# A change to a kernel

A Trainium2 kernel in raw Bass. Each change is traced through the code before it is run; then its result is given, and at the end why.

## The inputs

From the reference program:

~~~python
D_MODEL = 1024
BATCH = 1
SEQ = 256
DEPTH = 1
GLA_HEADS = 4
GLA_DK = 128
GLA_DV = 256
GLA_RANK = 16
GLA_TAU = 16.0
GLA_CHUNK = 64
MOBA_HEADS = 8
MOBA_DH = 64
MOBA_BLOCK = 256
MOBA_TOPK = 3
MOBA_Q_CHUNK = 16
REL_BUCKETS = 32
REL_MAX_DIST = 128
D_FF = 2816
CONV_W = 3
EPS = 1e-6
N_BRANCHES = 2
NEG_INF = -1e30
GLA_QK_W = GLA_HEADS * GLA_DK
GLA_V_W = GLA_HEADS * GLA_DV
MOBA_W = MOBA_HEADS * MOBA_DH
IN_SPLITS = (GLA_QK_W, GLA_QK_W, GLA_V_W, GLA_V_W, GLA_RANK, MOBA_W, MOBA_W, MOBA_W, N_BRANCHES * D_MODEL)
D_IN = 2 * GLA_QK_W + 2 * GLA_V_W + GLA_RANK + 3 * MOBA_W + N_BRANCHES * D_MODEL
D_MIX = D_MODEL
SB_HEADS = 8
SB_HEAD_DIM = 64
SB_WIDTH = SB_HEADS * SB_HEAD_DIM
POOL_WINDOWS = (2, 4, 8, 16)
POOL_GROUPS = len(POOL_WINDOWS)
POOL_WIDTH = D_MIX - SB_WIDTH
POOL_GROUP_DIM = POOL_WIDTH // POOL_GROUPS
IN_PROJ_COLS = 3 * SB_WIDTH + POOL_WIDTH
Q_BLOCK = 128
N_MEM = 256
MEM_HEADS = 4
MEM_HEAD_DIM = D_MODEL // MEM_HEADS
N_EXPERTS = 32
TOP_K = 4
def setup_inputs(seed=0):
    out = dict(first_inputs(seed))
    for name, value in second_inputs(seed + 1).items():
        if name != "x":
            out[name + "_2"] = value
    for name, value in third_inputs(seed + 2).items():
        if name != "x":
            out[name + "_3"] = value
    return out
def setup_inputs(seed=0):
    import zlib
    import numpy as np
    out = dict(_drawn_inputs(seed))
    spreads = {}
    factors = {'g_mem_q_2': 3.033,
     'b_expert_in_2': 5.637,
     'b_expert_out_2': 5.234,
     'l0_ffn1_norm_3': 3.948,
     'l0_a_q_norm_3': 8.0,
     'l0_a_k_norm_3': 8.0,
     'l0_idx_k_norm_3': 4.017,
     'l0_b_q_norm_3': 6.838,
     'l0_b_k_norm_3': 7.09,
     'l0_b_lq1_3': 3.402,
     'l0_b_lk1_3': 4.471,
     'l0_b_subln_3': 5.632,
     'l0_mem_norm_3': 8.0,
     'l0_mem_src_norm_3': 8.0,
     'l0_mem_q_norm_3': 8.0,
     'l0_mem_k_norm_3': 8.0,
     'l0_ffn2_norm_3': 7.668,
     'l1_ffn1_norm_3': 8.0,
     'l1_mix_norm_3': 8.0,
     'l1_c_q_norm_3': 8.0,
     'l1_c_k_norm_3': 8.0,
     'l1_c_rel_bias_3': 2.872,
     'l1_mem_norm_3': 8.0,
     'l1_mem_src_norm_3': 8.0,
     'l1_mem_q_norm_3': 8.0,
     'l1_mem_k_norm_3': 8.0,
     'l1_ffn2_norm_3': 28.255}
    for name, (base, spread) in spreads.items():
        noise = np.random.default_rng([zlib.crc32(name.encode()), seed]).standard_normal(out[name].shape)
        drawn = base * np.exp(spread * noise) if base else spread * noise
        out[name] = jnp.asarray(drawn.astype(out[name].dtype))
    for name, factor in factors.items():
        out[name] = (out[name] * factor).astype(out[name].dtype)
    return out
~~~

## The kernel

This version passes the check below. Parts that the changes do not touch are left out, as marked.

~~~python
import math
from contextlib import ExitStack
import numpy as np
import concourse.bass as bass
from concourse import mybir
F32 = mybir.dt.float32
ALU = mybir.AluOpType
ACT = mybir.ActivationFunctionType
AX_X = mybir.AxisListType.X
P = 128
T = 256
D = 1024
KT = D // P
CH = 4096
SLOTS = 5
# ... lines 16 to 18 left out
E = 32
LOT = 64
TOP = 4
MORE_LOTS = T * TOP // LOT
TAB = 512
MIX_HEADS, T5_HEADS, BAND_HEADS = 8, 12, 16
def layout(parts):
    at, out = 0, {}
# ... lines 27 to 96 left out
def rows(w):
# ... lines 98 to 159 left out
class Banks:
    def __init__(self, filled, emptied):
        self.filled, self.emptied = filled, emptied
        self.fills, self.of = [0] * 8, {}
    def begin(self, pe, key, bank):
        n = self.fills[bank]
        if n:
            pe.wait_ge(self.emptied[bank], n)
        self.fills[bank] += 1
        self.of[key] = (bank, n)
        return bank
    def skip(self, bank, times):
        self.fills[bank] += times
    def wait_filled(self, eng, key):
        bank, n = self.of[key]
        eng.wait_ge(self.filled[bank], n + 1)
        return bank
    def wait_emptied(self, eng, key):
        bank, n = self.of[key]
        eng.wait_ge(self.emptied[bank], n + 1)
def build(nc, stream, small_d, const_d, onehot_d, x_d, mem2_d, mem3_d, b_down_d, tables_d, out_d):
    n_chunks = stream.shape[0]
    with ExitStack() as ctx:
        def sb(name, cols, parts=P):
            return ctx.enter_context(nc.sbuf_tensor(f"sb_{name}", [parts, cols], F32))
        W = [sb(f"weights{s}", CH) for s in range(SLOTS)]
        X, H, SQ = sb("x", KT * T), sb("h", KT * T), sb("squares", KT * T)
        Q, K, O, R = sb("q", KT * T), sb("k", KT * T), sb("o", KT * T), sb("r", KT * T)
        V = sb("v", 3072)
        A = sb("a", 8192)
        EX, TR = sb("ex", 1024), sb("tr", 1024)
        ST, REV = sb("stats", 64), sb("reversal", P)
        NUMS = ctx.enter_context(nc.sbuf_tensor("sb_numbers", [P, 1 + MORE_LOTS], mybir.dt.int32))
        small, const = sb("small", N_SMALL), sb("const", N_CONST)
        PS = [ctx.enter_context(nc.psum_tensor(f"ps{b}", [P, 512], F32)) for b in range(8)]
        sems = {}
        def sem(name):
            if name not in sems:
                sems[name] = ctx.enter_context(nc.semaphore(name))
            return sems[name]
        banks = Banks([sem(f"bank{b}_filled") for b in range(8)], [sem(f"bank{b}_emptied") for b in range(8)])
        loaded = [sem(f"slot{s}_loaded") for s in range(SLOTS + 1)]
        released = sem("chunks_released")
        def S(name, a=0, b=None):
            lo, hi = SMALL[name]
            return small[:, lo + a:hi if b is None else lo + b]
        def C(name, a=0, b=None):
            lo, hi = CONST[name]
            return const[:, lo + a:hi if b is None else lo + b]
# ... lines 209 to 212 left out
        ident, ones, block64 = C("ident"), C("ones"), C("block64")
        eps6, eps5, eps6_8, eps6_m = (C("eps", i, i + 1) for i in range(4))
        moe_slots = W + [A[:, 0:CH]]
        MOE_FIRST = 35 + 14
        MOE_CHUNKS = 6
        def full(name, src, gain, dst, eps=eps6):
# ... lines 219 to 256 left out
        def half(buf, first, h, lo=0, n=T):
# ... lines 258 to 289 left out
        GLA = dict(EP=A[:, 4096:5120], EN=A[:, 5120:6144], KE=A[:, 6144:7168], KTOK=A[:, 7168:8192],
                   LOGA=SQ[:, 0:1024], T1=SQ[:, 1024:2048], ALR=EX[0:33, 0:T], AT=TR[:, :])
        STATE = [None, R[:, 0:1024], R[:, 1024:2048], A[:, 5120:6144]]
        GATES = A[:, 4096:8192]
        def x_added(eng, name):
            for i in range(4):
                banks.wait_emptied(eng, (name, i))
        def stick(h, kind):
            at = 4096 + (4 * (h % 2) + kind) * 512
            return A[:, at:at + 512]
        POOLED, POOL_B = TR[:, 0:4 * T], EX[:, 0:4 * T]
        LOGIT, LOGIT_B, TOP4 = O[:, 0:72], O[:, 100:136], O[:, 80:96]
        GATE_TOK, GATE_EXP, CHOSEN, PLACE = O[:, 160:224], O[:, 224:288], O[:, 288:352], O[:, 352:416]
# ... lines 303 to 317 stand in the diff
                self.loaded, self.loaded_base, self.freed = loaded, loaded_base, freed
# ... lines 319 to 334 stand in the diff
        SCORE, LEFT, LAM = A[:, 6144:6656], A[:, 6656:7168], A[:, 7168:7296]
        block = ctx.enter_context(nc.Block())
        @block.tensor
        def _(pe):
            chunk = [0]
            pending = [0]
            ring = [0]
            def mm(out, lhsT, rhs, start, stop, skip=False):
                ins = pe.matmul(out, lhsT, rhs, start=start, stop=stop, skip_group_check=skip)
                if pending[0]:
                    pending[0] = 0
                    ins.then_inc(released, 1)
                    return None
                return ins
            def next_chunk():
# ... lines 350 to 352 left out
                if c < MOE_FIRST:
                    slot, nth = c % SLOTS, c // SLOTS
                else:
                    slot = (c - moe_end) % SLOTS
                    nth = (c - moe_end) // SLOTS + loads_before_tail[slot]
                pe.wait_ge(loaded[slot], 16 * (nth + 1))
# ... lines 359 to 365 left out
            def fm(name, src, chunks, pairs=False):
                for c in range(chunks):
                    w = next_chunk()
                    for u in range(2):
                        b = ring_bank((name, 2 * c + u))
                        for m in range(2):
                            col = m * 256 + u * P if pairs else (2 * u + m) * P
# ... lines 373 to 442 left out
            def values(name, a, h, probs, ready):
# ... lines 444 to 446 left out
                base = 64 * (h % 2) if dh == 64 else 0
# ... lines 448 to 587 left out
            down("w_down", tiles(A, FT))
# ... lines 589 to 598 left out
            for i in range(8 + 2):
# ... lines 600 to 604 left out
                if 1 <= i <= 8:
# ... lines 606 to 611 left out
                    mm(PS[b][:, T:2 * T], C("later"), ls[:, T:2 * T], True, True).then_inc(banks.filled[b], 1)
# ... lines 613 to 657 left out
            for i in range(4):
                banks.begin(pe, ("moe", i), 4 + i)
            for m in range(KT):
                mm(PS[4 + m // 2][:, (m % 2) * T:(m % 2 + 1) * T], V[0:E, m * P:(m + 1) * P], GATE_T,
                   m % 2 == 0, False, True)
            assert chunk[0] == MOE_FIRST and not pending[0]
            first_lots.base[:] = banks.fills[0:4]
            first_lots.loaded_base[:] = [sum(1 for c in range(MOE_FIRST) if c % SLOTS == s) for s in range(SLOTS)] + [0]
# ... lines 666 to 735 stand in the diff
                    ins = pe.matmul(PS[0][0:E, 0:2], CHOSEN[:, t * E:(t + 1) * E], ones[:, 0:2], start=t == 0, stop=t == 1)
                ins.then_inc(sem("more_sums"), 1)
                pe.wait_ge(sem("more_steps"), 1)
                pe.matmul(PS[0][0:E, 0:2], C("strict")[0:E, 0:E], MORE[:, 8:10], start=True, stop=True
                          ).then_inc(sem("more_sums"), 1)
                pe.wait_ge(sem("more_steps"), 2)
                pe.matmul(PS[0][:, 0:MORE_LOTS], ones[0:E, :], MORE_E, start=True, stop=True)
                pe.matmul(PS[0][:, MORE_LOTS:2 * MORE_LOTS], ones[0:E, :], MORE_W, start=True, stop=True
                          ).then_inc(sem("more_sums"), 1)
# ... lines 745 to 755 stand in the diff
                swiglu(l, 1)
                sums(f"{l}_nmix")
                norm_done(pe, f"{l}_nmix")
                if l == "l0":
                    fm("l0_q", h, 2)
# ... lines 761 to 834 left out
        def _(act):
            steps = [0]
            def link(ins):
                steps[0] += 1
                ins.then_inc(sem("act_steps"), 1)
                act.wait_ge(sem("act_steps"), steps[0])
# ... lines 841 to 851 left out
            def squares(name, ready):
# ... lines 853 to 859 left out
                for u in range(-(-groups // 2)):
                    g = min(2, groups - 2 * u)
                    b = banks.wait_filled(act, (name, u))
                    act.activation(tile(SQ, 2 * u, g), PS[b][:, 0:g * T], ACT.Sqrt, bias=n["eps"],
                                   scale=n["inv"]).then_inc(banks.emptied[b], 1)
            def exps(slot, b):
                for t in range(2):
                    ins = act.activation(ex(slot)[:, t * T:(t + 1) * T], PS[b][:, t * T:(t + 1) * T], ACT.Exp,
                                         bias=stat("nmax", slot)[:, t:t + 1], accum_out=stat("sum", slot)[:, t:t + 1])
# ... lines 869 to 886 left out
            def copy_out(name, a, h):
                dh = a["dh"]
                base = 64 * (h % 2) if dh == 64 else 0
# ... lines 890 to 918 left out
            def emptied(name, n):
# ... lines 920 to 943 left out
            for u in range(2):
                b = banks.wait_filled(act, ("cum", u))
                act.activation(GLA["EP"][:, u * 512:(u + 1) * 512], PS[b][:, :], ACT.Exp, scale=1 / 16).then_inc(sem("gla_exp"), 1)
                act.activation(GLA["EN"][:, u * 512:(u + 1) * 512], PS[b][:, :], ACT.Exp, scale=-1 / 16).then_inc(banks.emptied[b], 1)
# ... lines 948 to 951 left out
            squares("n_gla", lambda eng: [banks.wait_emptied(eng, ("gla_o", g)) for g in range(4)])
# ... lines 953 to 974 left out
            for i in range(8 + 1):
                if i < 8:
# ... lines 977 to 982 left out
                    act.activation(t1, t1, ACT.Ln, bias=1.0).then_inc(sem("sb_softplus"), 1)
# ... lines 984 to 991 left out
            squares("n_sb", lambda eng: [banks.wait_emptied(eng, ("sb", "out", h_)) for h_ in range(8)])
            squares("n_pool", lambda eng: [banks.wait_emptied(eng, ("w_pool", u)) for u in range(2)])
            memory("b2", "n_memq2", "n_memkv2", 4, 2, False, x_ready("w_out2"))
            squares("n_moe", x_ready("mem2_o"))
            for t in range(2):
                act.wait_ge(sem("router_max"), t + 1)
                act.activation(GATE_EXP[:, t * E:(t + 1) * E], LOGIT[:, t * 36:t * 36 + E], ACT.Exp,
                               bias=ST[:, 20 + t:21 + t]).then_inc(sem("router_exp"), 1)
            for t in range(2):
                for u in range(2):
# ... lines 1002 to 1027 stand in the diff
                swiglu(l, 1, before)
                squares(f"{l}_nmix", x_ready(f"{l}_ffn1_down"))
                copies(f"{l}_q", Q, 4)
                copies(f"{l}_k", K, 4)
                copies_v(f"{l}_v", 2, 1024)
                if l == "l0":
# ... lines 1034 to 1038 left out
                if l == "l0":
                    squares("l0_nik", lambda eng: banks.wait_emptied(eng, "ik"))
# ... lines 1041 to 1049 left out
                    for hh in range(4):
                        for m in range(2):
                            act.wait_ge(sem("diff_max"), 2 * hh + m + 1)
                            b, _ = banks.of[("diff", "logits", hh, m)]
                            if hh:
                                banks.wait_filled(act, ("diff", "turned", hh - 1))
# ... lines 1056 to 1060 left out
                    squares("l0_nsub", lambda eng: [banks.wait_emptied(eng, ("diff", "out", q)) for q in range(4)])
# ... lines 1062 to 1068 left out
        def _(dve):
            steps = [0]
            def link(ins):
                steps[0] += 1
                ins.then_inc(sem("dve_steps"), 1)
                dve.wait_ge(sem("dve_steps"), steps[0])
# ... lines 1075 to 1086 left out
                    ins = dve.scalar_tensor_tensor(out=n["dst"][:, i * T:(i + 1) * T], in0=n["src"][:, i * T:(i + 1) * T],
                                                   scalar=n["gain"](i), in1=tile(SQ, i // n["group"]),
                                                   op0=ALU.mult, op1=ALU.mult)
# ... lines 1090 to 1152 left out
            at = GLA["AT"].rearrange("p (n i) -> p n i", i=P)
# ... lines 1154 to 1158 left out
            for c in range(3):
                for u in range(2):
# ... lines 1161 to 1165 left out
                    for g in range(2):
                        col = (2 * u + g) * T + 64 * c + 63
# ... lines 1168 to 1180 left out
            for name, g in (("branch_a", 0), ("branch_b", 1)):
                for i in range(4):
                    b = banks.wait_filled(dve, (name, i))
                    banks.wait_emptied(dve, ("gates", 4 * g + i))
                    gate = tile(GATES, 8 * g + 2 * i, 2)
# ... lines 1186 to 1193 left out
            for j in range(FT):
# ... lines 1195 to 1197 left out
                for k, s in ((1, 1), (0, 2)):
                    for m in range(2):
                        c = m * FT + j
                        last = dve.scalar_tensor_tensor(out=e[:, m * T + s:(m + 1) * T], in0=PS[b][:, m * T:(m + 1) * T - s],
# ... lines 1202 to 1217 left out
            for i in range(4):
                sh = 1 << i
                dst = bufs[i % 2]
# ... lines 1221 to 1232 left out
            for i in range(8 + 2):
                if i < 8:
# ... lines 1235 to 1239 left out
                    sp = stick(i, 2)
                    link(dve.scalar_tensor_tensor(out=sp, in0=PS[b][:, :], scalar=0.0, in1=t1, op0=ALU.max, op1=ALU.add))
                    dve.tensor_tensor(ls, sp, C("strict"), ALU.mult).then_inc(sem("sb_stay"), 1)
                    dve.tensor_tensor(t1, PS[b][:, :], sp, ALU.subtract).then_inc(banks.emptied[b], 1)
                if 1 <= i <= 8:
# ... lines 1245 to 1248 left out
                    dve.tensor_tensor(d, d, PS[b][:, :], ALU.subtract).then_inc(banks.emptied[b], 1)
# ... lines 1250 to 1252 left out
                    dve.tensor_tensor(stick(hh, 3), stick(hh, 0), C("strict"), ALU.mult).then_inc(sem("sb_w"), 1)
            for u in range(2):
# ... lines 1255 to 1258 left out
                ins.then_inc(banks.emptied[b], 1)
# ... lines 1260 to 1272 left out
            ins.then_inc(banks.emptied[b], 1)
            banks.wait_emptied(dve, "router")
            for t in range(2):
# ... lines 1276 to 1278 left out
                dve.tensor_scalar(ST[:, 20 + t:21 + t], TOP8[:, 0:1], -1.0, None, ALU.mult).then_inc(sem("router_max"), 1)
# ... lines 1280 to 1286 left out
                link(dve.tensor_tensor(g, chosen, GATE_EXP[:, t * E:(t + 1) * E], ALU.mult))
                link(dve.tensor_reduce(ST[:, 26:27], g, AX_X, ALU.add))
                link(dve.reciprocal(ST[:, 27:28], ST[:, 26:27]))
                dve.tensor_scalar(g, g, ST[:, 27:28], None, ALU.mult).then_inc(sem("gates_ready"), 1)
            b = banks.wait_filled(dve, "places")
            link(dve.tensor_tensor(PLACE, PS[b][:, 0:2 * E], CHOSEN, ALU.mult))
            link(dve.tensor_reduce(ST[:, 30:31], PS[b][:, 2 * E:3 * E], AX_X, ALU.max))
            dve.tensor_scalar(PLACE, PLACE, -1.0, None, ALU.add).then_inc(banks.emptied[b], 1)
# ... lines 1295 to 1333 stand in the diff
                dve.wait_ge(sem("more_sums"), 1)
                link_more(dve.memset(m(8, 2), 0.0))
                link_more(dve.tensor_copy(m(0), PS[0][0:E, 0:1]))
                for r in lots:
                    ins = dve.tensor_scalar(m(r), m(0), float(r * LOT), None, ALU.is_gt)
                link_more(ins)
                dve.tensor_reduce(m(8), m(1, len(lots)), AX_X, ALU.add).then_inc(sem("more_steps"), 1)
# ... lines 1341 to 1345 left out
                    link_more(dve.tensor_scalar(MORE_OH[:, (r - 1) * MORE_LOTS:r * MORE_LOTS], C("number")[0:E, 0:MORE_LOTS],
                                           m(3 + r), None, ALU.is_equal))
                oh = lambda r: MORE_OH[:, (r - 1) * MORE_LOTS:r * MORE_LOTS]
                link_more(dve.tensor_scalar(MORE_W, oh(1), float(T - LOT), None, ALU.mult))
                link_more(dve.tensor_copy(MORE_E, oh(1)))
                for r in lots[1:]:
                    link_more(dve.scalar_tensor_tensor(out=MORE_W, in0=oh(r), scalar=float(T - r * LOT), in1=MORE_W,
                                                  op0=ALU.mult, op1=ALU.add))
                    link_more(dve.tensor_tensor(MORE_E, MORE_E, oh(r), ALU.add))
                dve.tensor_scalar(MORE_E, MORE_E, C("row")[0:E, :], None, ALU.mult).then_inc(sem("more_steps"), 1)
                dve.wait_ge(sem("more_sums"), 3)
# ... lines 1357 to 1374 stand in the diff
                swiglu(l, 1)
                norm_out(f"{l}_nmix")
                norm_out(f"{l}_nq")
                norm_out(f"{l}_nk")
                if l == "l0":
# ... lines 1380 to 1382 left out
                dve.wait_ge(sem(f"bias{nb}_loaded"), 32)
                bt = A[:, 0:heads * 512].rearrange("p (h q k) -> p h q k", h=heads, q=2)
                dve.memset(bt[64:128, :, 0, 64:T], NEG).then_inc(sem(f"bias{nb}_masked"), 1)
                dve.memset(bt[0:64, :, 0, P:T], NEG).then_inc(sem(f"bias{nb}_masked"), 1)
                dve.memset(bt[64:128, :, 1, 192:T], NEG).then_inc(sem(f"bias{nb}_masked"), 1)
                if l == "l0":
# ... lines 1389 to 1416 left out
                    dve.tensor_scalar(ATT["dsa"]["mask"], LEFT, -1.0, -NEG, ALU.add, ALU.mult).then_inc(sem("dsa_mask"), 1)
                    dve.tensor_tensor(LAM[:, 0:64], S("lam", 0, 64), S("lam", 64, 128), ALU.mult)
                    link(dve.tensor_tensor(LAM[:, 64:128], S("lam", 128, 192), S("lam", 192, 256), ALU.mult))
                    dve.tensor_reduce(ST[:, 22:24], LAM.rearrange("p (a b) -> p a b", a=2), AX_X, ALU.add).then_inc(sem("lam_sums"), 1)
# ... lines 1421 to 1424 left out
                    for hh in range(4):
                        for m in range(2):
                            b = banks.wait_filled(dve, ("diff", "logits", hh, m))
                            maxima("diff", hh, b, m)
                            dve.tensor_scalar(stat("nmax", m), stat("max", m), -1.0, None, ALU.mult).then_inc(sem("diff_max"), 1)
# ... lines 1430 to 1436 left out
                        dve.tensor_tensor(ex(0), ex(0), ex(1), ALU.add).then_inc(sem("diff_probs"), 1)
# ... lines 1438 to 1440 left out
                    dve.tensor_scalar(O[:, 4 * T:], O[:, 4 * T:], 1.0 - LAMBDA_INIT, None, ALU.mult).then_inc(sem("subln_scaled"), 1)
# ... lines 1442 to 1448 left out
        def _(sp):
            def load(c, slot, dst):
                sp.dma_start(dst, stream[c]).then_inc(loaded[slot], 16)
            for c in range(SLOTS):
                load(c, c, W[c][:, :])
            whole = MOE_FIRST // SLOTS
            with sp.Fori(1, whole) as i:
                for s in range(SLOTS):
                    sp.wait_ge(released, i * SLOTS + (s + 1 - SLOTS))
                    load(i * SLOTS + s, s, W[s][:, :])
# ... lines 1459 to 1488 stand in the diff
                load(tail + s, s, W[s][:, :])
            whole = (n_chunks - tail) // SLOTS
            with sp.Fori(1, whole) as i:
                for s in range(SLOTS):
                    sp.wait_ge(released, i * SLOTS + (tail + s + 1 - SLOTS))
                    load(i * SLOTS + (tail + s), s, W[s][:, :])
            for c in range(tail + whole * SLOTS, n_chunks):
                sp.wait_ge(released, c - SLOTS + 1)
                load(c, (c - tail) % SLOTS, W[(c - tail) % SLOTS][:, :])
        @block.gpsimd
        def _(pool):
# ... lines 1500 to 1509 left out
            def load_bias(i, n, ready):
                ready()
                dst = A[:, 0:n * 512].rearrange("p (h q k) -> p h q k", h=n, q=2)
                for t in range(2):
                    src = bass.AP(tensor=tables_d.tensor, offset=i * 16 * TAB + P - P * t, ap=[[1, P], [TAB, n], [1, T]])
                    pool.dma_start(dst[:, :, t, :], src).then_inc(sem(f"bias{i}_loaded"), 16)
# ... lines 1516 to 1521 left out
            pool.dma_start(O[:, :], mem2_d).then_inc(sem("mem2_loaded"), 16)
            for i in range(4):
                banks.wait_filled(pool, ("mem2_o", i))
            pool.dma_start(V[0:E, 0:D], b_down_d).then_inc(sem("b_down_loaded"), 16)
            for l in ("l0", "l1"):
# ... lines 1527 to 1531 left out
                pool.dma_start(O[:, :], mem3_d).then_inc(sem(f"{l}_mem_loaded"), 16)
# ... lines 1533 to 1555 left out
~~~

## The check

Each version is built for the chip and then run in the instruction-level simulator with its race detector on. The run must end, and the outputs must be finite and agree with the reference within bounds. A version can fail by a data race, a semaphore race, a deadlock, NaN or inf, wrong values, a read of memory that it has not written, or a refusal by the build. The simulator fills memory that was never written with NaN and refuses most reads of bytes that still belong to an earlier tile.

## Change 1, to the kernel above

~~~diff
--- before.py
+++ after.py
@@ -303,15 +303,21 @@
         GATE_T = O[0:E, 512:768]
         TOP8, ZERO, IDX_W = ST[:, 32:40], ST[:, 56:58], ST[:, 40:56]
         H_TOK = R
-        XG, Y, HID = Q[:, 0:512], Q[:, 512:1024], Q[:, 1024:1536]
-        GATE_H = [Q[:, 1536 + 256 * i:1792 + 256 * i] for i in range(2)]
-        UP_H = [K[:, 256 * i:256 * i + 256] for i in range(2)]
-        SIG_H = [K[:, 512 + 256 * i:768 + 256 * i] for i in range(2)]
-        PAIRS = [K[:, 1024 + 512 * i:1536 + 512 * i] for i in range(2)]
-        Y_TOK, SPREAD = SQ[0:LOT, 0:1024], SQ[0:LOT, 1024:1280]
-        PICK, PICK_G = SQ[:, 1280:1280 + 2 * LOT], SQ[:, 1408:1408 + 2 * LOT]
+        PAIR = 2 * LOT
+        UPS = Q
+        XG, HID = K[:, 0:KT * PAIR], K[:, KT * PAIR:2 * KT * PAIR]
+        UPS_T = [V[:, 1024 * i:1024 * i + 512] for i in range(2)]
+        SIG_T = [V[:, 1024 * i + 512:1024 * i + 768] for i in range(2)]
+        Y_TOK, SPREAD = SQ[:, 0:D], SQ[:, D + 4 * PAIR:D + 4 * PAIR + T]
+        PICK, PICK_G = SQ[:, D:D + 2 * PAIR], SQ[:, D + 2 * PAIR:D + 4 * PAIR]
+        PAIR_CHUNKS = [(s, c) for s in range(2) for c in range(4)] + [(s, 4 + c) for s in range(2) for c in range(2)]
         moe_order = [(MOE_FIRST + j) % SLOTS for j in range(SLOTS)] + [SLOTS]
-        LOT_FILLS = [2, 2, 2, 1]
+        PAIR_FILLS = [5, 4, 6, 4]
+        GATHERED = [(3, 0), (2, 0)]
+        MULTIPLIED = [[(0, 0), (1, 0), (2, 1), (3, 1)], [(0, 1), (1, 1), (3, 2), (0, 2)]]
+        TURNED = [(2, 2), (2, 3), (1, 2), (0, 3)]
+        RESULT = [[(2, 4), (3, 3)], [(1, 3), (0, 4)]]
+        GATES_TURNED = (2, 5)
         class Lots:
             def __init__(self, tag, filled, emptied, base, loaded, loaded_base, freed):
                 self.tag, self.filled, self.emptied, self.base = tag, filled, emptied, base
@@ -319,16 +325,16 @@
             def sem(self, name):
                 return sem(f"{self.tag}_{name}")
             def fill(self, i, bank, k):
-                return i * LOT_FILLS[bank] + (self.base[bank] + k)
-            def wait_filled(self, eng, i, bank, k):
-                eng.wait_ge(self.filled[bank], self.fill(i, bank, k) + 1)
-            def wait_emptied(self, eng, i, bank, k):
-                eng.wait_ge(self.emptied[bank], self.fill(i, bank, k) + 1)
+                return i * PAIR_FILLS[bank] + (self.base[bank] + k)
+            def wait_filled(self, eng, i, fill):
+                eng.wait_ge(self.filled[fill[0]], self.fill(i, *fill) + 1)
+            def wait_emptied(self, eng, i, fill):
+                eng.wait_ge(self.emptied[fill[0]], self.fill(i, *fill) + 1)
         first_lots = Lots("expert", banks.filled, banks.emptied, [0] * 4, loaded, [0] * (SLOTS + 1), released)
         more_lots = Lots("more", [sem(f"more_bank{b}_filled") for b in range(4)],
                          [sem(f"more_bank{b}_emptied") for b in range(4)], [1] * 4,
                          [sem(f"more_slot{i}_loaded") for i in range(SLOTS + 1)], [0] * (SLOTS + 1), sem("more_chunks_released"))
-        MORE, MORE_OFF, MORE_POS = O[0:E, 416:448], O[:, 448:464], O[:, 464:466]
+        MORE, MORE_OFF, MORE_POS = O[0:E, 416:448], O[:, 448:464], O[:, 464:468]
         MORE_OH, MORE_W, MORE_E = O[0:E, 768:816], O[0:E, 816:832], O[0:E, 832:848]
         def index_head(pair, j):
             return 4 * (pair // 2) + pair % 2 + 2 * j
@@ -666,70 +672,90 @@
             for t in range(2):
                 for u in range(2):
                     banks.wait_emptied(pe, ("h_tok", t, u))
-            def lot(i, L):
-                def begin(b, k):
-                    pe.wait_ge(L.emptied[b], L.fill(i, b, k))
-                def weights(j):
-                    slot = moe_order[j]
-                    pe.wait_ge(L.loaded[slot], (i + (L.loaded_base[slot] + 1)) * 16)
+            def spread(last=False):
+                for m in range(KT):
+                    ins = pe.matmul(PS[4 + m // 2][:, (m % 2) * T:(m % 2 + 1) * T], Y_TOK[:, m * P:(m + 1) * P],
+                                    SPREAD, start=False, stop=last, skip_group_check=True)
+                    if last and m % 2:
+                        ins.then_inc(banks.filled[4 + m // 2], 1)
+            def pair(i, L):
+                used = [0]
+                def begin(fill):
+                    pe.wait_ge(L.emptied[fill[0]], L.fill(i, *fill))
+                    return PS[fill[0]]
+                def weights():
+                    n = used[0]
+                    used[0] += 1
+                    slot = moe_order[n % MOE_CHUNKS]
+                    pe.wait_ge(L.loaded[slot], (i * 2 + (n // MOE_CHUNKS + L.loaded_base[slot] + 1)) * 16)
                     return moe_slots[slot]
+                def turn(c):
+                    L.wait_emptied(pe, i, MULTIPLIED[1][c])
+                    ps = begin(TURNED[c])
+                    for q in range(4):
+                        ins = pe.transpose(ps[:, q * PAIR:(q + 1) * PAIR], UPS[:, c * 512 + q * P:c * 512 + (q + 1) * P], ident)
+                        if q == 0:
+                            ins.then_inc(L.freed, 1)
+                    ins.then_inc(L.filled[TURNED[c][0]], 1)
                 pe.wait_ge(L.sem("picked"), i + 1)
-                begin(0, 0)
-                for d in range(KT):
-                    for t in range(2):
-                        ins = pe.matmul(PS[0][:, d * LOT:(d + 1) * LOT], H_TOK[:, t * D + d * P:t * D + (d + 1) * P],
-                                        PICK[:, t * LOT:(t + 1) * LOT], start=t == 0, stop=t == 1)
-                ins.then_inc(L.filled[0], 1)
-                begin(1, 0)
+                for g, fill in enumerate(GATHERED):
+                    ps = begin(fill)
+                    for q in range(4):
+                        for t in range(2):
+                            d = 4 * g + q
+                            ins = pe.matmul(ps[:, q * PAIR:(q + 1) * PAIR], H_TOK[:, t * D + d * P:t * D + (d + 1) * P],
+                                            PICK[:, t * PAIR:(t + 1) * PAIR], start=t == 0, stop=t == 1)
+                    ins.then_inc(L.filled[fill[0]], 1)
+                begin(MULTIPLIED[0][1])
+                begin(MULTIPLIED[0][0])
+                spread()
+                for fill in GATHERED:
+                    L.wait_emptied(pe, i, fill)
+                for s in range(2):
+                    for c in range(4):
+                        w = weights()
+                        ps = begin(MULTIPLIED[s][c])
+                        for k in range(KT):
+                            ins = pe.matmul(ps[:, :], XG[:, k * PAIR:(k + 1) * PAIR], w[:, k * 512:(k + 1) * 512],
+                                            start=k == 0, stop=k == KT - 1)
+                            if k == 0 and (s == 0 and c or s == 1 and c < 2):
+                                ins.then_inc(L.freed, 1)
+                        ins.then_inc(L.filled[MULTIPLIED[s][c][0]], 1)
+                        if s == 1 and c:
+                            turn(c - 1)
+                for s in range(2):
+                    ps = [begin(fill) for fill in RESULT[s]]
+                    for c in range(2):
+                        w = weights()
+                        for k in range(4 * c, 4 * c + 4):
+                            if s == 0 and k in (0, 4, 6):
+                                pe.wait_ge(L.sem("hidden"), i * 4 + {0: 2, 4: 3, 6: 4}[k])
+                            for n in range(2):
+                                ins = pe.matmul(ps[n][:, :], HID[:, k * PAIR:(k + 1) * PAIR],
+                                                w[:, (k % 4) * D + n * 512:(k % 4) * D + (n + 1) * 512],
+                                                start=k == 0, stop=k == KT - 1, skip_group_check=True)
+                                if s == 1 and k == 4 * c and n == 0:
+                                    ins.then_inc(L.freed, 1)
+                                if k == KT - 1:
+                                    ins.then_inc(L.filled[RESULT[s][n][0]], 1)
+                        if s == 0 and c == 0:
+                            turn(3)
+                pe.wait_ge(L.sem("picked_gates"), i + 1)
+                ps = begin(GATES_TURNED)
                 for t in range(2):
-                    ins = pe.transpose(PS[1][0:LOT, t * P:(t + 1) * P], PICK_G[:, t * LOT:(t + 1) * LOT], ident)
-                ins.then_inc(L.filled[1], 1)
-                L.wait_emptied(pe, i, 0, 0)
-                for half in range(2):
-                    begin(2 + half, 0)
-                    for c in (2 * half, 2 * half + 1):
-                        w = weights(c)
-                        for u in range(2):
-                            for m in range(2):
-                                at, col = m * 256 + (2 * (c % 2) + u) * LOT, m * 256 + u * P
-                                for k in range(KT):
-                                    ins = pe.matmul(PS[2 + half][:, at:at + LOT], w[:, k * 512 + col:k * 512 + col + P],
-                                                    XG[:, k * LOT:(k + 1) * LOT], start=k == 0, stop=k == KT - 1)
-                                    if c and u == 0 and m == 0 and k == 0:
-                                        ins.then_inc(L.freed, 1)
-                    ins.then_inc(L.filled[2 + half], 1)
-                begin(0, 1)
-                for c in range(2):
-                    w = weights(4 + c)
-                    pe.wait_ge(L.sem("hidden"), i * 2 + (c + 1))
-                    for k in range(4):
-                        for m in range(KT):
-                            ins = pe.matmul(PS[0][:, m * LOT:(m + 1) * LOT], w[:, k * D + m * P:k * D + (m + 1) * P],
-                                            HID[:, (4 * c + k) * LOT:(4 * c + k + 1) * LOT],
-                                            start=c == 0 and k == 0 and m == 0, stop=c == 1 and k == 3, skip_group_check=True)
-                            if k == 0 and m == 0:
-                                ins.then_inc(L.freed, 1)
-                ins.then_inc(L.filled[0], 1)
-                L.wait_emptied(pe, i, 0, 1)
-                for g in range(2):
-                    begin(1 + g, 1)
-                    for q in range(4):
-                        m = 4 * g + q
-                        ins = pe.transpose(PS[1 + g][0:LOT, q * P:(q + 1) * P], Y[:, m * LOT:(m + 1) * LOT], ident)
-                        if m == 0:
-                            ins.then_inc(L.freed, 1)
-                    ins.then_inc(L.filled[1 + g], 1)
-                for g in range(2):
-                    L.wait_emptied(pe, i, 1 + g, 1)
-                    for m in range(4 * g, 4 * g + 4):
-                        ins = pe.matmul(PS[4 + m // 2][:, (m % 2) * T:(m % 2 + 1) * T], Y_TOK[:, m * P:(m + 1) * P],
-                                        SPREAD, start=False, stop=False, skip_group_check=True)
-                ins.then_inc(L.sem("done"), 1)
-            with pe.Fori(0, E) as e:
-                lot(e, first_lots)
+                    ins = pe.transpose(ps[:, t * P:(t + 1) * P], PICK_G[:, t * PAIR:(t + 1) * PAIR], ident)
+                    if t == 0:
+                        ins.then_inc(L.freed, 1)
+                ins.then_inc(L.filled[GATES_TURNED[0]], 1)
+            def results_copied(L, n):
+                for b in range(4):
+                    pe.wait_ge(L.emptied[b], n * PAIR_FILLS[b] + L.base[b])
+            with pe.Fori(0, E // 2) as i:
+                pair(i, first_lots)
             for b in range(4):
-                banks.skip(b, LOT_FILLS[b] * E)
+                banks.skip(b, PAIR_FILLS[b] * (E // 2))
             chunk[0] += MOE_CHUNKS * E
+            results_copied(first_lots, E // 2)
             pe.wait_ge(sem("counted"), 1)
             with pe.If(pe.value_load(NUMS[0:1, 0:1]) > LOT):
                 for t in range(2):
@@ -745,11 +771,10 @@
                 pe.wait_ge(sem("more_listed"), 1)
                 for b in range(4):
                     pe.sem_inc(more_lots.filled[b], 1)
-                with pe.Fori(0, MORE_LOTS) as i:
-                    lot(i, more_lots)
-            for i in range(4):
-                ins = pe.matmul(PS[4 + i][:, 0:2], ident, ZERO, start=False, stop=True, skip_group_check=True)
-                ins.then_inc(banks.filled[4 + i], 1)
+                with pe.Fori(0, MORE_LOTS // 2) as i:
+                    pair(i, more_lots)
+                results_copied(more_lots, MORE_LOTS // 2)
+            spread(last=True)
             ring[0] = 0
             sums("n_final2")
             for l in ("l0", "l1"):
@@ -1002,26 +1027,35 @@
                     copy(("h_tok", t, u), H_TOK[:, t * D + u * 512:t * D + (u + 1) * 512])
             copy("gates_turned", GATE_T, lambda b: PS[b][0:E, 0:T])
             act.wait_ge(sem("counted"), 1)
-            def lot(i, L):
-                L.wait_filled(act, i, 0, 0)
-                act.activation(XG, PS[0][:, :], ACT.Copy).then_inc(L.emptied[0], 1)
-                L.wait_filled(act, i, 1, 0)
-                act.activation(SPREAD, PS[1][0:LOT, 0:T], ACT.Copy).then_inc(L.emptied[1], 1)
-                for half in range(2):
-                    act.wait_ge(L.sem("gate"), i * 2 + (half + 1))
-                    act.activation(SIG_H[half], GATE_H[half], ACT.Sigmoid, scale=1.702).then_inc(L.sem("sigmoid"), 1)
-                L.wait_filled(act, i, 0, 1)
-                act.activation(Y, PS[0][:, :], ACT.Copy).then_inc(L.emptied[0], 1)
-                L.wait_filled(act, i, 1, 1)
-                act.activation(Y_TOK[:, 0:512], PS[1][0:LOT, :], ACT.Copy).then_inc(L.emptied[1], 1)
-            with act.Fori(0, E) as e:
-                lot(e, first_lots)
+            def pair(i, L):
+                def copy_of(fill, dst, rows=slice(0, P), cols=512):
+                    L.wait_filled(act, i, fill)
+                    act.activation(dst, PS[fill[0]][rows, 0:cols], ACT.Copy).then_inc(L.emptied[fill[0]], 1)
+                def sigmoid(c):
+                    act.wait_ge(L.sem("gate"), i * 4 + (c + 1))
+                    act.activation(SIG_T[c % 2], UPS_T[c % 2][:, 0:256], ACT.Sigmoid, scale=1.702).then_inc(L.sem("sigmoid"), 1)
+                for g, fill in enumerate(GATHERED):
+                    copy_of(fill, XG[:, g * 512:(g + 1) * 512])
+                for s in range(2):
+                    own = slice(s * LOT, (s + 1) * LOT)
+                    for c in range(4):
+                        copy_of(MULTIPLIED[s][c], UPS[own, c * 512:(c + 1) * 512], own)
+                        if s == 1 and c:
+                            sigmoid(c - 1)
+                sigmoid(3)
+                for s in range(2):
+                    own = slice(s * LOT, (s + 1) * LOT)
+                    for n in range(2):
+                        copy_of(RESULT[s][n], Y_TOK[own, n * 512:(n + 1) * 512], own)
+                copy_of(GATES_TURNED, SPREAD, cols=T)
+            with act.Fori(0, E // 2) as i:
+                pair(i, first_lots)
             with act.If(act.value_load(NUMS[0:1, 0:1]) > LOT):
                 act.wait_ge(sem("more_listed"), 1)
                 for b in range(4):
                     act.sem_inc(more_lots.emptied[b], 1)
-                with act.Fori(0, MORE_LOTS) as i:
-                    lot(i, more_lots)
+                with act.Fori(0, MORE_LOTS // 2) as i:
+                    pair(i, more_lots)
             squares("n_final2", x_ready("moe"))
             before = lambda eng: norm_done(eng, "n_final2")
             for l in ("l0", "l1"):
@@ -1295,39 +1329,46 @@
             banks.wait_emptied(dve, "places")
             dve.tensor_copy(NUMS[:, 0:1], ST[:, 30:31]).then_inc(sem("counted"), 1)
             dve.wait_ge(sem("counted"), 1)
+            dve.memset(Y_TOK, 0.0)
+            link(dve.memset(SPREAD, 0.0))
             def pick(i, L, e, place):
-                dve.wait_ge(L.filled[3], L.fill(i, 3, 0))
                 for t in range(2):
-                    dve.tensor_scalar(PICK[:, t * LOT:(t + 1) * LOT], C("number"), place(t), None, ALU.is_equal)
-                    ins = dve.tensor_scalar(PICK_G[:, t * LOT:(t + 1) * LOT], C("number"), place(t),
-                                            GATE_TOK[:, bass.ds(e + t * E, 1)], ALU.is_equal, ALU.mult)
+                    for s in range(2):
+                        at = t * PAIR + s * LOT
+                        ins = dve.tensor_scalar(PICK[:, at:at + LOT], C("number"), place(s, t), None, ALU.is_equal)
                 ins.then_inc(L.sem("picked"), 1)
+                dve.wait_ge(L.filled[GATES_TURNED[0]], L.fill(i, GATES_TURNED[0], 0))
+                for t in range(2):
+                    for s in range(2):
+                        at = t * PAIR + s * LOT
+                        ins = dve.tensor_scalar(PICK_G[:, at:at + LOT], C("number"), place(s, t),
+                                                GATE_TOK[:, bass.ds(e(s) + t * E, 1)], ALU.is_equal, ALU.mult)
+                ins.then_inc(L.sem("picked_gates"), 1)
             def hidden(i, L, e):
-                bias = S("b_up")[:, bass.ds(e * 16, 16)].rearrange("p (m h j) -> p m h j", m=2, h=2)
-                for half in range(2):
-                    L.wait_filled(dve, i, 2 + half, 0)
-                    four = lambda ap: ap.rearrange("p (m j t) -> p m j t", m=2, t=LOT)
-                    z, g, u = PAIRS[half], GATE_H[half], UP_H[half]
-                    dve.tensor_tensor(four(z), four(PS[2 + half][:, :]),
-                                      bias[:, :, half, :].unsqueeze(3).broadcast_to([P, 2, 4, LOT]), ALU.add
-                                      ).then_inc(L.emptied[2 + half], 1)
-                    L.wait_emptied(dve, i, 2 + half, 0)
-                    dve.tensor_scalar(g, z[:, 0:256], 7.0, None, ALU.min).then_inc(L.sem("gate"), 1)
-                    dve.tensor_scalar(u, z[:, 256:512], 7.0, -7.0, ALU.min, ALU.max).then_inc(L.sem("up"), 1)
-                    dve.wait_ge(L.sem("up"), i * 2 + (half + 1))
+                for c in range(4):
+                    L.wait_filled(dve, i, TURNED[c])
+                    z = UPS_T[c % 2]
+                    g, u = z[:, 0:256], z[:, 256:512]
+                    by_lot = lambda ap, s: ap.rearrange("p (m j s t) -> p m j s t", m=2, j=2, s=2)[:, :, :, s, :]
+                    for s in range(2):
+                        bias = S("b_up")[:, bass.ds(e(s) * 16, 16)].rearrange("p (m j) -> p m j", m=2)[:, :, 2 * c:2 * c + 2]
+                        ins = dve.tensor_tensor(by_lot(z, s), by_lot(PS[TURNED[c][0]][:, :], s),
+                                                bias.unsqueeze(3).broadcast_to([P, 2, 2, LOT]), ALU.add)
+                    ins.then_inc(L.emptied[TURNED[c][0]], 1)
+                    L.wait_emptied(dve, i, TURNED[c])
+                    dve.tensor_scalar(g, g, 7.0, None, ALU.min).then_inc(L.sem("gate"), 1)
+                    dve.tensor_scalar(u, u, 7.0, -7.0, ALU.min, ALU.max).then_inc(L.sem("up"), 1)
+                    dve.wait_ge(L.sem("up"), i * 4 + (c + 1))
                     dve.scalar_tensor_tensor(out=u, in0=u, scalar=1.0, in1=g, op0=ALU.add, op1=ALU.mult
                                              ).then_inc(L.sem("gate_up"), 1)
-                    dve.wait_ge(L.sem("gate_up"), i * 2 + (half + 1))
-                    dve.wait_ge(L.sem("sigmoid"), i * 2 + (half + 1))
-                    dve.tensor_tensor(HID[:, half * 256:(half + 1) * 256], u, SIG_H[half], ALU.mult
+                    dve.wait_ge(L.sem("gate_up"), i * 4 + (c + 1))
+                    dve.wait_ge(L.sem("sigmoid"), i * 4 + (c + 1))
+                    dve.tensor_tensor(HID[:, c * 256:(c + 1) * 256], u, SIG_T[c % 2], ALU.mult
                                       ).then_inc(L.sem("hidden"), 1)
-            def turned(i, L):
-                L.wait_filled(dve, i, 2, 1)
-                dve.tensor_copy(Y_TOK[:, 512:1024], PS[2][0:LOT, :]).then_inc(L.emptied[2], 1)
-            with dve.Fori(0, E) as e:
-                pick(e, first_lots, e, lambda t: PLACE[:, bass.ds(e + t * E, 1)])
-                hidden(e, first_lots, e)
-                turned(e, first_lots)
+            with dve.Fori(0, E // 2) as i:
+                expert = lambda s: i * 2 + s
+                pick(i, first_lots, expert, lambda s, t: PLACE[:, bass.ds(expert(s) + t * E, 1)])
+                hidden(i, first_lots, expert)
             with dve.If(dve.value_load(NUMS[0:1, 0:1]) > LOT):
                 m = lambda a, n=1: MORE[:, a:a + n]
                 lots = range(1, T // LOT)
@@ -1357,18 +1398,19 @@
                 link_more(dve.tensor_scalar(MORE_OFF, PS[0][:, MORE_LOTS:2 * MORE_LOTS], -1.0, float(T), ALU.mult, ALU.add))
                 dve.tensor_copy(NUMS[:, 1:1 + MORE_LOTS], PS[0][:, 0:MORE_LOTS]).then_inc(sem("more_listed"), 1)
                 dve.wait_ge(sem("more_listed"), 1)
-                dve.wait_ge(more_lots.filled[3], 1)
-                with dve.Fori(0, MORE_LOTS) as i:
-                    e = dve.value_load(NUMS[0:1, bass.ds(i + 1, 1)], min_val=0, max_val=E - 1)
-                    dve.wait_ge(more_lots.filled[3], more_lots.fill(i, 3, 0))
-                    for t in range(2):
-                        ins = dve.tensor_tensor(MORE_POS[:, t:t + 1], PLACE[:, bass.ds(e + t * E, 1)],
-                                                MORE_OFF[:, bass.ds(i, 1)], ALU.subtract)
+                dve.wait_ge(more_lots.filled[GATES_TURNED[0]], 1)
+                with dve.Fori(0, MORE_LOTS // 2) as i:
+                    lot_experts = [dve.value_load(NUMS[0:1, bass.ds(i * 2 + (1 + s), 1)], min_val=0, max_val=E - 1)
+                                   for s in range(2)]
+                    expert = lambda s: lot_experts[s]
+                    for s in range(2):
+                        for t in range(2):
+                            ins = dve.tensor_tensor(MORE_POS[:, 2 * s + t:2 * s + t + 1], PLACE[:, bass.ds(expert(s) + t * E, 1)],
+                                                    MORE_OFF[:, bass.ds(i * 2 + s, 1)], ALU.subtract)
                     ins.then_inc(sem("more_placed"), 1)
                     dve.wait_ge(sem("more_placed"), i + 1)
-                    pick(i, more_lots, e, lambda t: MORE_POS[:, t:t + 1])
-                    hidden(i, more_lots, e)
-                    turned(i, more_lots)
+                    pick(i, more_lots, expert, lambda s, t: MORE_POS[:, 2 * s + t:2 * s + t + 1])
+                    hidden(i, more_lots, expert)
             add_x("moe")
             norm_out("n_final2")
             for l in ("l0", "l1"):
@@ -1459,30 +1501,36 @@
             for c in range(whole * SLOTS, MOE_FIRST):
                 sp.wait_ge(released, c - SLOTS + 1)
                 load(c, c % SLOTS, W[c % SLOTS][:, :])
-            for j in range(MOE_CHUNKS):
-                c = MOE_FIRST + j
-                if j < SLOTS:
-                    sp.wait_ge(released, c - SLOTS + 1)
+            at = lambda n: MOE_FIRST + PAIR_CHUNKS[n][0] * MOE_CHUNKS + PAIR_CHUNKS[n][1]
+            for n in range(2 * MOE_CHUNKS):
+                slot = moe_order[n % MOE_CHUNKS]
+                if n < SLOTS:
+                    sp.wait_ge(released, MOE_FIRST + n - SLOTS + 1)
+                elif n == SLOTS:
+                    x_added(sp, "w_down")
                 else:
-                    x_added(sp, "w_down")
-                load(c, moe_order[j], moe_slots[moe_order[j]][:, :])
-            with sp.Fori(1, E) as e:
-                for j in range(MOE_CHUNKS):
-                    sp.wait_ge(released, e * MOE_CHUNKS + (MOE_FIRST + j + 1 - MOE_CHUNKS))
-                    load(e * MOE_CHUNKS + (MOE_FIRST + j), moe_order[j], moe_slots[moe_order[j]][:, :])
+                    sp.wait_ge(released, MOE_FIRST + n - MOE_CHUNKS + 1)
+                load(at(n), slot, moe_slots[slot][:, :])
+            with sp.Fori(1, E // 2) as i:
+                for n in range(2 * MOE_CHUNKS):
+                    slot = moe_order[n % MOE_CHUNKS]
+                    sp.wait_ge(released, i * (2 * MOE_CHUNKS) + (MOE_FIRST + n + 1 - MOE_CHUNKS))
+                    load(i * (2 * MOE_CHUNKS) + at(n), slot, moe_slots[slot][:, :])
             tail = MOE_FIRST + MOE_CHUNKS * E
             sp.wait_ge(sem("counted"), 1)
             with sp.If(sp.value_load(NUMS[0:1, 0:1]) > LOT):
                 sp.wait_ge(sem("more_listed"), 1)
-                sp.wait_ge(sem("expert_done"), E)
+                sp.wait_ge(released, tail)
                 sp.sem_inc(more_lots.freed, MOE_CHUNKS)
-                with sp.Fori(0, MORE_LOTS) as i:
-                    e = sp.value_load(NUMS[0:1, bass.ds(i + 1, 1)], min_val=0, max_val=E - 1)
-                    for j in range(MOE_CHUNKS):
-                        sp.wait_ge(more_lots.freed, i * MOE_CHUNKS + (j + 1))
-                        sp.dma_start(moe_slots[moe_order[j]][:, :], stream[e * MOE_CHUNKS + (MOE_FIRST + j)]
-                                     ).then_inc(more_lots.loaded[moe_order[j]], 16)
-                sp.wait_ge(sem("more_done"), MORE_LOTS)
+                with sp.Fori(0, MORE_LOTS // 2) as i:
+                    lot_experts = [sp.value_load(NUMS[0:1, bass.ds(i * 2 + (1 + s), 1)], min_val=0, max_val=E - 1)
+                                   for s in range(2)]
+                    for n, (s, c) in enumerate(PAIR_CHUNKS):
+                        slot = moe_order[n % MOE_CHUNKS]
+                        sp.wait_ge(more_lots.freed, i * (2 * MOE_CHUNKS) + (n + 1))
+                        sp.dma_start(moe_slots[slot][:, :], stream[lot_experts[s] * MOE_CHUNKS + (MOE_FIRST + c)]
+                                     ).then_inc(more_lots.loaded[slot], 16)
+                sp.wait_ge(more_lots.freed, MOE_CHUNKS * (MORE_LOTS + 1))
             for s in range(SLOTS):
                 j = moe_order.index(s)
                 sp.wait_ge(released, tail - MOE_CHUNKS + j + 1)
~~~

### Trace

1. The hunks, in order.
 - Hunk 1: buffers are re-laid. UPS takes all of Q, K is XG plus HID, V holds UPS_T and SIG_T, and SQ holds Y_TOK, PICK, PICK_G and SPREAD. New fill tables cover banks 0 to 3.
 - Hunk 2: the fill helpers take (bank, k); MORE_POS widens to four columns.
 - Hunk 3 (PE): `lot` becomes `pair`, with a delayed `spread`, 12 chunks per trip, and 16 trips.
 - Hunk 4 (PE): the more path runs 8 pairs; a final `spread(last=True)` replaces the ZERO matmuls.
 - Hunk 5 (ACT): copies and sigmoids.
 - Hunk 6 (DVE): two memsets, the picks and `hidden`.
 - Hunk 7 (DVE): the more path.
 - Hunk 8 (SP): load order, and `done` removed.

2. Extents. LOT=64 gives PAIR=128.
 - K: XG 0:1024 and HID 1024:2048 fill its 2048 columns exactly.
 - Q: UPS takes 4·512 = 2048.
 - V: the last end is 1024+768 = 1792, under 3072.
 - SQ: Y_TOK 0:1024, PICK 1024:1280, PICK_G 1280:1536, SPREAD 1536:1792, disjoint within 2048.
 - O: MORE_POS 464:468 ends below GATE_T at 512.

3. Do the fill numbers match PE's order?
 - Bank 0: s0c0 (0), s1c0 (1), s1c3 (2), turn 3 (3), result s1 n1 (4): five.
 - Bank 1: s0c1, s1c1, turn 2, result s1 n0: four.
 - Bank 2: gather 1, s0c2, turn 0, turn 1, result s0 n0, gates: six.
 - Bank 3: gather 0, s0c3, s1c2, result s0 n1: four.
 PAIR_FILLS = [5, 4, 6, 4] agrees, and each k rises in issue order. `begin` waits for all earlier fills to be emptied. ACT and DVE both increment one emptied semaphore, but each increment follows a fill that itself waited for the one before, so no wait can be met by the wrong increment. The same chain keeps two engines out of one bank.

4. Weight releases, since some increments are conditional.
 - Chunks 0 to 4 are freed by the first matmuls of s0c1, s0c2, s0c3, s1c0 and s1c1.
 - Chunk 5 (s1c1) is freed by turn 0, 6 by turn 1, 7 by turn 2, 8 (s0 down c0) by turn 3.
 - Chunk 9 is freed at s1 down c0, 10 at s1 down c1, 11 by the first gates transpose.
 That is twelve, each on an instruction after the chunk's last reader. The Trainium skill's TensorE page states that MATMULs start and complete in program order, so an increment covers the earlier readers.

5. SP against that.
 - n=0 waits released ≥ 45 and fills slot (49)%5 = 4, last held by chunk 44: right.
 - n=6 waits 50, the first MoE chunk's release.
 - In trip i=1, n=0 waits 12+44 = 56 = 49+7, so chunk 6 of trip 0 is free; it used the same slot.
 - In trip 15, n=11 waits 180+49+6 = 235 = 49+180+6, so chunk 5 of that trip is free: right.
 PE's wait `(i * 2 + (n // MOE_CHUNKS + ...base + 1)) * 16` counts two loads per slot per trip. PAIR_CHUNKS equals PE's use order. The tail waits 241-6+j+1, which is chunk 6+j of the last trip.

6. Deadlock question, one trip.
 - ACT copies s1c1, then waits gate 0. DVE needs turn 0, which PE issues after s1c1 and which needs only the copy of s1c0.
 - ACT copies s1c2, then waits gate 1. Turn 1 needs the copy of s1c1 and bank 2 emptied by DVE's c=0; both come.
 - ACT copies s1c3, then waits gate 2; turn 2 follows s1c3's matmuls and needs the copy of s1c2.
 - Sigmoid 3 needs turn 3, which PE issues after down c0 of s0. That needs hidden ≥ 2, hence sigmoid 1, already passed.
 - PE's k=4 and k=6 then need hidden 3 and 4.
 - Result s1 begins (1,3) and (0,4), emptied by DVE's c=2 and c=3.
 - Gates need `picked_gates`, issued before `hidden`.
 No cycle forms.

7. Does `spread` read Y_TOK and SPREAD too soon? In trip i, begins of (3,0), (2,0), (1,0) and (0,0) precede it. They demand emptied for result fills (3,3), (2,4), (1,3), (0,4) and gates (2,5) of trip i-1, which are ACT's copies. In trip 0 the bytes come from `dve.memset(Y_TOK, 0.0)` and the linked SPREAD memset, ahead of `picked`, which PE waits on; zeros are added. ACT's overwrites follow fills that PE issues after `spread`. Ordered both ways.

8. Overwrites by DVE. PICK for trip i+1 is written after trip i's `hidden` saw TURNED fills, later than the gathers. PICK_G waits `L.filled[2] >= fill(i, 2, 0)`, which includes the previous gates transposes. HID of trip i+1 is written after turn 0 of i+1, behind trip i's result matmuls. V held b_down, but its PE readers precede the turns. SIG_T c+2 is written after gate c+2, which DVE issues after its read of SIG_T c.

9. DVE read-after-write: the Vector page warns that its drain does not protect this. z is followed by `L.wait_emptied(dve, i, TURNED[c])`; g and u by the `up` wait; the product by `gate_up`; MORE_POS by `more_placed`. All are covered.

10. Values. A turned block q = 2m+u gives columns (m j s t), as `by_lot` splits it. The bias m·8 + 2c + u matches the old (m h j) index. HID block 2c+u meets w row block k%4 of down chunk k//4, as before; hidden waits 2, 3, 4 match two k per c. Each lot keeps its own 64 rows, and ACT reads and writes the same partitions. Foreign rows are finite and never copied. SPREAD row s·64+place carries that lot's gate.

11. Operands: `by_lot` leaves three free dims, as `four` had; one PSUM input only; ACT slices start at 0 or 64. PICK slices keep width LOT to match `C("number")`.

12. More path. PE has `results_copied(first_lots, 16)` before reusing PS[0]. The first more `spread` adds the last first pair. DVE's `filled[2] >= 1` follows PE's `sem_inc`, after that copy wait, so PICK_G is safe. Freed totals 6 + 8·12 = 102 = 6·17, the final SP wait. The NUMS index peaks at 14+2 = 16 of 17 columns.

13. End: `spread(last=True)` is preceded by results_copied on either path, and increments filled[4..7] once each at odd m. `banks.skip` adds 80, 64, 96, 64, matching the increments. The removed `done` semaphores lose both printed waits; whether a left-out line waits on one is not shown.

14. Weighing: no fault stands. The riskiest access is the delayed `spread` over Y_TOK and SPREAD; it is closed by `begin(MULTIPLIED[0][1])` and `begin(MULTIPLIED[0][0])` after the gather begins, and by `results_copied`. The forecast is a pass, with a remainder for unseen lines.

Verdict before the run: it passes the check (chance of passing: 87 in 100).

### Result

The version passed the check.

## Why change 1 passed

A near version deadlocked:

~~~text
DeadlockException: Deadlock detected!
simulate(): machine quiescent with 38 timeline(s) still parked — deadlock:
  Core 0: PE waits for SP, SP waits for PE.
  The program has branches, so an instruction said to be still to come may never run.
  Core 0: PE is stuck at I-2492 (Matmult, kernel.py:734): slot3_loaded (Sem119) is 304 and must be >=
~~~

From that version to this one:

~~~diff
--- before.py
+++ after.py
@@ -695,5 +695,5 @@
                     for q in range(4):
                         ins = pe.transpose(ps[:, q * PAIR:(q + 1) * PAIR], UPS[:, c * 512 + q * P:c * 512 + (q + 1) * P], ident)
-                        if c > 0 and q == 0:
+                        if q == 0:
                             ins.then_inc(L.freed, 1)
                     ins.then_inc(L.filled[TURNED[c][0]], 1)
~~~

It holds because PE releases as many chunks as SP waits for: twelve a pair. The easiest place to break this is `turn`, whose release stands in for s1c1's chunk. `if q == 0:` lets turn 0 free chunk 5; the near version's `if c > 0 and q == 0:` gave eleven.

The message gives 304 on `slot3_loaded`, which is 19 loads. Ten came before the experts (chunks 3, 8 to 48), so nine came in the pairs. Slot 3 serves n=4 and n=10, so the missing tenth load is n=10 of trip 4, and PE's wait formula gives 320 there.

SP waits for `released` ≥ 4·12 + 49 + 10 + 1 − 6 = 102. In the near version PE had released 49 + 4·11 = 93 before trip 4, plus eight in it: s0c1, s0c2, s0c3, s1c0, s1c1 and turns 1, 2 and 3. That is 101. The ninth sits on the first s1 down matmul, behind the stuck one or on it. PE waits for SP and SP for PE, as the message says.

In trip 3 the same wait was met exactly, 90 against 90. With turn 0's release, trip 4 has 49 + 48 + 9 = 106, four to spare. The rule comes from the code: releases per trip must equal the `2 * MOE_CHUNKS` in SP's wait.

On a chip. No chip run of this version is shown, and a pass in the simulator leaves that open.

The trace in hindsight. The forecast was right. Step 4 decided it: it listed all twelve releases by carrier, with turn 0 freeing chunk 5, the very increment the near version lacked. Step 5 then matched them to SP's waits; its 45, 50, 56 and 235 recount correctly. Step 6 found no PE, ACT and DVE cycle but left SP to steps 4 and 5.

Step 13 named a left-out line that might still wait on a `done` semaphore; the pass settles that no such wait blocks this run. The pass alone does not show that the branch for more lots ran, so step 12 rests on its own counting.

To carry over. When a loop's slot releases are moved onto conditional instructions, count the increments of one whole trip against the per-trip stride in the loader's wait; a shortfall of one can pass several trips on slack before it deadlocks.
